# A change to a kernel

A Trainium2 kernel in raw Bass. Each change is traced through the code before it is run; then its result is given, and at the end why.

## The inputs

From the reference program:

~~~python
D_MODEL = 2048
BATCH = 1
SEQ = 512
DEPTH = 1
D_CONV = D_MODEL // 2
CONV_WIDTH = 31
D_POOL = D_MODEL // 2
POOL_WINDOWS = (2, 4, 8, 16)
N_POOL_GROUPS = len(POOL_WINDOWS)
POOL_GROUP_DIM = D_POOL // N_POOL_GROUPS
N_BRANCHES = 2
D_IN_PROJ = 2 * D_CONV + D_POOL + N_BRANCHES * D_MODEL
D_FF = 5632
FFN_CONV_WIDTH = 3
PLE_DIM = 256
EPS = 1e-6
kernel_name = "hybrid_conformer_pool_gated_block"
_drawn_inputs = setup_inputs
def setup_inputs(seed: int = 0) -> dict:
    key = jax.random.key(seed)
    ks = jax.random.split(key, 32)
    nrm = lambda k, shape, scale: jax.random.normal(k, shape, jnp.float32) * scale
    gain = lambda k, n: 1.0 + 0.01 * jax.random.normal(k, (n,), jnp.float32)
    return {
        "x": nrm(ks[0], (BATCH, SEQ, D_MODEL), 1.0),
        "p": nrm(ks[1], (DEPTH, BATCH, SEQ, PLE_DIM), 1.0),
        "mix_pre_g": gain(ks[2], D_MODEL),
        "w_in": nrm(ks[3], (D_MODEL, D_IN_PROJ), D_MODEL ** -0.5),
        "conv_a_w": nrm(ks[4], (CONV_WIDTH, D_CONV), CONV_WIDTH ** -0.5),
        "conv_a_b": nrm(ks[5], (D_CONV,), 0.01),
        "ln_a_g": gain(ks[6], D_CONV),
        "ln_a_b": nrm(ks[7], (D_CONV,), 0.01),
        "w_a_out": nrm(ks[8], (D_CONV, D_MODEL), D_CONV ** -0.5),
        "pool_w": nrm(ks[9], (N_POOL_GROUPS, POOL_GROUP_DIM, POOL_GROUP_DIM), POOL_GROUP_DIM ** -0.5),
        "pool_scale": 1.0 + 0.1 * jax.random.normal(ks[10], (D_POOL,), jnp.float32),
        "w_b_out": nrm(ks[11], (D_POOL, D_MODEL), D_POOL ** -0.5),
        "w_o": nrm(ks[12], (D_MODEL, D_MODEL), D_MODEL ** -0.5),
        "mix_post_g": gain(ks[13], D_MODEL),
        "ffn_pre_g": gain(ks[14], D_MODEL),
        "w_up": nrm(ks[15], (D_MODEL, 2 * D_FF), D_MODEL ** -0.5),
        "conv_f_w": nrm(ks[16], (FFN_CONV_WIDTH, 2 * D_FF), FFN_CONV_WIDTH ** -0.5),
        "conv_f_b": nrm(ks[17], (2 * D_FF,), 0.01),
        "w_down": nrm(ks[18], (D_FF, D_MODEL), D_FF ** -0.5),
        "ffn_post_g": gain(ks[19], D_MODEL),
        "w_ple": nrm(ks[20], (PLE_DIM, D_MODEL), PLE_DIM ** -0.5),
        "w_ple_gate": nrm(ks[21], (D_MODEL, D_MODEL), D_MODEL ** -0.5),
        "ple_post_g": gain(ks[22], D_MODEL),
    }
def setup_inputs(seed=0):
    import zlib
    import numpy as np
    out = dict(_drawn_inputs(seed))
    spreads = {}
    factors = {'mix_pre_g': 6.708,
     'conv_a_b': 23.226,
     'ln_a_g': 46.657,
     'ln_a_b': 49.544,
     'mix_post_g': 30.668,
     'ffn_pre_g': 36.441,
     'conv_f_b': 37.076,
     'ffn_post_g': 173.955,
     'ple_post_g': 200.0}
    for name, (base, spread) in spreads.items():
        noise = np.random.default_rng([zlib.crc32(name.encode()), seed]).standard_normal(out[name].shape)
        drawn = base * np.exp(spread * noise) if base else spread * noise
        out[name] = __import__('jax').numpy.asarray(drawn.astype(out[name].dtype))
    for name, factor in factors.items():
        out[name] = (out[name] * factor).astype(out[name].dtype)
    return out
~~~

## The kernel

This version passes the check below. Parts that the changes do not touch are left out, as marked.

~~~python
from contextlib import ExitStack
import numpy as np
import concourse.bass as bass
from concourse import mybir
F32 = mybir.dt.float32
F32R = mybir.dt.float32r
ALU = mybir.AluOpType
ACT = mybir.ActivationFunctionType
AX = mybir.AxisListType
P = 128
TOK = 512
BLK = TOK // P
# ... lines 13 to 20 left out
CONV_W = 31
PAD = CONV_W - 1
# ... lines 23 to 29 left out
GRP = 4
NGRP = FC // GRP
# ... lines 32 to 40 left out
U_S = U_F + 4 * GRP
NS = FC - GRP
TOKH = TOK // 2
# ... lines 44 to 75 left out
T_G = T_F + 2 * GRP
# ... lines 77 to 85 left out
C_CFB = C_CAW + CONV_W * HC
# ... lines 87 to 130 left out
    def settle(self, but=0):
# ... lines 132 to 138 left out
def build(nc, x, x_t, columns, p_t, w_in, w_a_out, pool_w, w_b_out, w_o, mix_post_g, w_up, w_down, ffn_post_g, w_ple,
# ... lines 140 to 145 left out
    with ctx:
# ... lines 147 to 154 left out
        FULL = DC * TOK * 4
# ... lines 156 to 180 left out
        s3_hi = place("s3_hi", [P, HC, TOKH], F32R, r4)
        s3_raw = place("s3_raw", [P, HC, TOKH], F32, r4 + FULL // 4)
        s3_lo = place("s3_lo", [P, HC, TOKH], F32R, r4 + FULL // 4)
# ... lines 184 to 256 left out
        sum_ready, p1_ready, c_taken = sem("sum_ready"), sem("p1_ready"), sem("c_taken")
# ... lines 258 to 266 left out
        hi_ready, lo_ready, units_done = sem("hi_ready"), sem("lo_ready"), sem("units_done")
# ... lines 268 to 328 left out
        def _(sp):
# ... lines 330 to 381 left out
            for c in range(1, GRP):
# ... lines 383 to 403 left out
            for g in range(NS):
                n, gate, val = PRODUCTS * g, GRP + g, FC + GRP + g
# ... lines 406 to 428 left out
        def _(pool):
# ... lines 430 to 459 left out
            for c in range(GRP):
                if c == GRP - 2:
                    add_unit(T1, w_up[GRP, 0])
                    add_unit(T3, w_up[FC + GRP, 1])
                store_products(c)
            for g in range(NS):
                n = PRODUCTS * (g + 1)
                if g < NS - 1:
                    add_unit(n + T1, w_up[GRP + g + 1, 0])
                    add_unit(n + T3, w_up[FC + GRP + g + 1, 1])
                if g > 0:
                    store_products(GRP + g - 1)
# ... lines 472 to 564 left out
        def _(pe):
# ... lines 566 to 701 left out
            def up(u, t, first=False):
                for w in range(2 if first else 0, 2 * GRP):
                    if first and w == 2 * GRP - 1:
# ... lines 705 to 708 left out
            operands = {
                W22: (lambda k: s3_hi[:, k], lambda k: s3_lo[:, k]),
# ... lines 711 to 804 left out
        def _(act):
# ... lines 806 to 820 left out
            def step(u, ahead=True):
                act.wait_ge(units_done, (u + 1).value())
                if ahead:
                    split(u + SLOTS)
# ... lines 825 to 994 left out
            for c in range(GRP):
# ... lines 996 to 1002 left out
                else:
                    step(u)
                    step(u + 1)
                    if c == GRP - 1:
# ... lines 1007 to 1009 left out
                    if c == GRP - 1:
                        high_sum(s3_hi, s3_raw, 3)
# ... lines 1012 to 1029 left out
            def val_tap(c):
                act.wait_ge(val_scaled, c - GRP + 1)
                first_tap(val_c, up_val, c, 1)
            def gate_tap(c):
                act.wait_ge(gate_scaled, c - GRP + 1)
                first_tap(gate_c, up_gate, c, 0)
            for g in range(NS):
                n, before = PRODUCTS * g, GRP + g - 1
# ... lines 1038 to 1147 left out
        def _(dve):
# ... lines 1149 to 1151 left out
            def step(u):
                split(u + SLOTS)
# ... lines 1154 to 1182 left out
                dve.wait_ge(ring_in[SLOT[n]], landed(n))
                q = DOWN[n - N_DOWN][3]
                dve.wait_ge(sum_ready, sums_made(max(m for m in range(N_DOWN, n) if mat_of(m) == T2 and DOWN[m - N_DOWN][3] == q)))
                dve.tensor_tensor(raw_of(n + 1), raw_of(n + 1), raw_of(n), ALU.add).then_inc(sum_ready, 1)
            def scale_tile(dst, t, bank=None):
                dve.tensor_tensor(dst, ps[:, t.slot(4) if bank is None else bank], r_bc[:], ALU.mult).then_inc(tiles_taken, 1)
            def token_factors(n, blocks=slice(0, BLK)):
                dve.wait_ge(std_ready, n)
                op(dve.reciprocal(rstd[:, blocks], std[:, blocks]))
                op.settle()
            def diagonals():
                for b in range(BLK):
                    ins = dve.tensor_scalar(diag[:, b], ident[:], rstd[:, b:b + 1], None, ALU.mult)
                ins.then_inc(diag_ready, 1)
            def factors_spread(k, bank, dst):
                dve.wait_ge(spread_done, k)
                op(dve.tensor_copy(dst[:], ps[:, bank]))
                op.settle()
            def low(dst, src, hi, done):
                dve.tensor_tensor(dst, src, as_f32(hi), ALU.subtract).then_inc(done, 1)
            def scaled_low(dst, src, scale, hi, done):
                dve.scalar_tensor_tensor(out=dst, in0=src, scalar=scale, in1=as_f32(hi), op0=ALU.mult, op1=ALU.subtract).then_inc(done, 1)
            def add_rows(dst, src, b, base, done):
                dve.scalar_tensor_tensor(out=dst, in0=src, scalar=rstd[:, b:b + 1], in1=base, op0=ALU.mult, op1=ALU.add).then_inc(done, 1)
            def sum_groups(squares, blocks=slice(0, BLK)):
                dve.wait_ge(squares_ready, squares)
                dve.tensor_reduce(row_sum[:, blocks], sums[:, blocks], AX.X, ALU.add).then_inc(row_sums_ready, 1)
            def param(base, q):
                return par[:, q.c + base:q.c + base + 1] if q.i is None else par[:, bass.ds(q.i * q.k + (q.c + base), 1)]
            def add_square(c):
                dve.wait_ge(x_squared, c + 1)
                if c > 1:
                    dve.wait_ge(x_added, c - 1)
                dve.tensor_tensor(acc[:], sq[:, 0] if c == 1 else acc[:], sq[:, c % 2], ALU.add).then_inc(x_added, 1)
            dve.wait_ge(par_in0, 16)
            for c in range(DC):
                dve.wait_ge(turned_hi, c + 1)
                scaled_low(xg_lo[:, c], xt_raw[:, c], param(C_MIXPRE, At(c)), xg_hi[:, c], turned_split)
                if c in FIRST_SPLITS:
                    split(At(FIRST_SPLITS.index(c)))
                if c > HC:
                    add_square(c - HC)
            for k in range(2):
                step(At(U_A + k))
            for c in range(HC, DC):
                add_square(c)
            dve.wait_ge(par_in1, 16)
            dve.wait_ge(consts_ready, 3 + PPAD)
            for k in range(2, 4):
                step(At(U_A + k))
            dve.wait_ge(std_ready, 1)
            op(dve.reciprocal(r_bc[:], tmp[:]))
            op.settle()
            op(dve.memset(a_conv[:, :, 0:PAD], 0.0))
            op(dve.memset(acc[:], 0.0))
            op.settle()
            def conv_taps(c, first, last):
                chunk = lambda k: flat(a_conv[:, bass.ds(c, 1), k:k + TOK])
                both = (conv_acc[:], sq[:, 1])
                for k in range(first, last):
                    weight = par[:, bass.ds(c + (C_CAW + k * HC), 1)]
                    op.settle(but=1 if k > 0 else 0)
                    if k == 0:
                        op(dve.tensor_scalar(both[0], chunk(0), weight, par[:, bass.ds(c + C_CAB, 1)], ALU.mult, ALU.add))
                    elif k == 1:
                        op(dve.tensor_scalar(both[1], chunk(1), weight, None, ALU.mult))
                    else:
                        op(dve.scalar_tensor_tensor(out=both[k % 2], in0=chunk(k), scalar=weight, in1=both[k % 2],
                                                    op0=ALU.mult, op1=ALU.add))
                if last == CONV_W:
                    op.settle()
                    op(dve.tensor_tensor(chunk(PAD), both[0], both[1], ALU.add))
                    op.settle()
                    op(dve.tensor_tensor(acc[:], acc[:], chunk(PAD), ALU.add))
            def glu_product(dst, t, sigmoids):
                scale_tile(tmp[:], t)
                dve.wait_ge(tiles_taken, (t + 1).value())
                dve.wait_ge(sigmoid_ready, sigmoids.value())
                op(dve.tensor_tensor(dst, tmp[:], sig[:], ALU.mult))
            def glu_chunks(i, js):
# ... lines 1263 to 1268 stand in the diff
                        scale_tile(scaled[:], t)
                    else:
                        step(u)
                        conv_taps(i, *taps[0])
                        step(u + 1)
                        scale_tile(scaled[:], t)
                        conv_taps(i, *taps[1])
                        step(u + 2)
                        conv_taps(i, *taps[2])
                        step(u + 3)
                    glu_product(flat(a_conv[:, bass.ds(i * 2 + j, 1), PAD:]), t + 1, at(G_A + j + 1, 2))
                    conv_taps(i, *taps[3])
            glu_chunks(0, (0, 1))
            per = 2 + CONV_W + 2
            with dve.Fori(1, HC // 2) as i:
                op.enter(i, per, start=1)
                glu_chunks(i, (0, 1))
            op.leave(HC // 2, per, start=1)
            op(dve.memset(u_pool[:, 0:PPAD], 0.0))
            def pooled_low(c):
                dve.wait_ge(pooled_hi_ready, c + 1)
                low(pooled_lo[:, c], pool_f[:], pooled_hi[:, c], pooled_ready)
            TAPS_B = (0, 6, 12, 17, 22, 25, 28, 30, CONV_W)
            for c in range(HC):
                w = WINDOWS[c // 2]
                step(At(U_B + 2 * c))
                if c > 0:
                    pooled_low(c - 1)
                conv_taps(HC // 2, TAPS_B[c], TAPS_B[c + 1])
                step(At(U_B + 2 * c + 1))
                scale_tile(u_pool[:, PPAD:], At(T_B + c))
                dve.wait_ge(tiles_taken, T_B + c + 1)
                have, s = 1, u_pool
                while have < w:
                    dst = s_pool[:, have.bit_length() % 2]
                    op.settle()
                    op(dve.tensor_tensor(dst[:, 2 * have - 1:], s[:, 2 * have - 1:], s[:, have - 1:PPAD + TOK - have], ALU.add))
                    s, have = dst, 2 * have
                op.settle()
                op(dve.tensor_tensor(pool_f[:, 0:w - 1], s[:, PPAD:PPAD + w - 1], inv_count[:, 0:w - 1], ALU.mult))
                op.settle()
                op(dve.tensor_tensor(pool_f[:, 0:w - 1], pool_f[:, 0:w - 1], u_pool[:, PPAD:PPAD + w - 1], ALU.subtract))
                dve.scalar_tensor_tensor(out=pool_f[:, w - 1:], in0=s[:, PPAD + w - 1:], scalar=1.0 / w,
                                         in1=u_pool[:, PPAD + w - 1:], op0=ALU.mult, op1=ALU.subtract).then_inc(pool_f_ready, 1)
                dve.wait_ge(pool_f_ready, c + 1)
            def gated(dst, t, sigmoids, done):
                dve.wait_ge(sigmoid_ready, sigmoids.value())
                dve.tensor_tensor(dst, ps[:, t.slot(4)], sig[:], ALU.mult).then_inc(done, 1)
            def m1_taps(j):
                return ((8 * j, 8 * j + 3), (8 * j + 3, 8 * j + 5), (8 * j + 5, min(8 * j + 8, CONV_W)))
            step(At(U_M1 - 2))
            pooled_low(HC - 1)
            step(At(U_M1 - 1))
            scale_tile(scaled[:], At(T_M1))
            for n in range(2):
                for c in range(4 * n, 4 * n + 4):
                    dve.wait_ge(mixed_hi_ready, c + 1)
                    scaled_low(mixed_lo[:, c], ps[:, MAP_BANKS[c]], param(C_PSC, At(c)), mixed_hi[:, c], mixed_ready)
                step(At(U_M1 + n))
            step(At(U_M1 + 2))
            gated(merged[:, 0], At(T_M1 + 1), At(G_M1 + 1), tiles_taken)
            conv_taps(HC // 2 + 1, 0, 8)
            for j in range(1, 4):
                u, t, taps = At(U_M1 + 3 * j), At(T_M1 + 2 * j), m1_taps(j)
                step(u)
                conv_taps(HC // 2 + 1, *taps[0])
                step(u + 1)
                scale_tile(scaled[:], t)
                conv_taps(HC // 2 + 1, *taps[1])
                step(u + 2)
                gated(merged[:, j], t + 1, At(G_M1 + j + 1), tiles_taken)
                conv_taps(HC // 2 + 1, *taps[2])
            per = CONV_W + 2
            with dve.Fori(1, 3) as i:
                op.enter(i, per, start=1)
                for j in range(4):
                    c, taps = i + (HC // 2 + 1), m1_taps(j)
                    u, t = At(U_M1 + 3 * j, i, 12), At(T_M1 + 2 * j, i, 8)
                    step(u)
                    conv_taps(c, *taps[0])
                    step(u + 1)
                    scale_tile(scaled[:], t)
                    conv_taps(c, *taps[1])
                    step(u + 2)
                    gated(flat(merged[:, bass.ds(i * 4 + j, 1)]), t + 1, At(G_M1 + j + 1, i, 4), tiles_taken)
                    conv_taps(c, *taps[2])
# ... lines 1355 to 1460 left out
            def sum_1():
                dve.wait_ge(turned_split, 2 * DC)
                op(dve.tensor_tensor(s3_raw[:], part(xg_hi, first_half, far), part(xg_lo, first_half, far), ALU.add))
                op.settle()
                op(dve.tensor_tensor(s1_raw[:], s3_raw[:], part(xg_hi, second_half, far), ALU.subtract))
# ... lines 1466 to 1475 left out
            def last_taps(dst, src, c, j, taps, tally, between=None):
                weight = lambda k: par[:, C_CFW + (2 * k + j) * FC + c:C_CFW + (2 * k + j) * FC + c + 1]
                dve.wait_ge(first_tap_ready, taps)
                op(dve.scalar_tensor_tensor(out=dst[:], in0=src[:, 1:1 + TOK], scalar=weight(1), in1=dst[:], op0=ALU.mult, op1=ALU.add))
                if between is not None:
                    between()
                op.settle()
                tally(dve.scalar_tensor_tensor(out=dst[:], in0=src[:, 2:2 + TOK], scalar=weight(2), in1=dst[:], op0=ALU.mult, op1=ALU.add))
            gate_done = lambda ins: ins.then_inc(gate_conv_ready, 1)
            def product(c):
                op.settle()
                dve.wait_ge(gelu_ready, c + 1)
                both = g_chunk(c)
                dve.tensor_tensor(both, both, val_c.rearrange("p (h t) -> p h t", h=2), ALU.mult).then_inc(ff_ready, 1)
            def block_sums(quad, part):
                at = g_blocks(quad)
                dve.wait_ge(ff_ready, 4 * quad + 4)
                if part == 0:
                    dve.wait_ge(units_done, U_S)
                    if quad > 0:
                        dve.wait_ge(gx_out[(quad - 1) % 2], g_stored(quad - 1))
                    dve.tensor_tensor(at[T1], at[None], at[T4], ALU.subtract).then_inc(gsum_ready, 1)
                    dve.tensor_tensor(at[T3], at[None], at[W11], ALU.subtract).then_inc(gsum_ready, 1)
                else:
                    dve.wait_ge(gsum_ready, 4 * quad + 1)
                    dve.tensor_tensor(at[T2], at[W11], at[T1], ALU.subtract).then_inc(gsum_ready, 1)
                    dve.wait_ge(gsum_ready, 4 * quad + 3)
                    dve.tensor_tensor(at[W22], at[W21], at[T2], ALU.subtract).then_inc(gsum_ready, 1)
            def sum_unit(n, a, b):
                for m in (a, b):
                    if mat_of(m) == T2:
                        dve.wait_ge(sum_ready, sums_made(m))
                    elif adds(m):
                        dve.wait_ge(ring_added[SLOT[m]], added(m))
                    else:
                        dve.wait_ge(ring_in[SLOT[m]], landed(m))
                if max(n, a, b) >= RING:
                    dve.wait_ge(units_done, U_S + max(n, a, b) - RING + 1)
                dve.tensor_tensor(raw_of(n), raw_of(a), raw_of(b), ALU.add).then_inc(sum_ready, 1)
            def second_sum(n):
                sum_unit(n + T2, n + T1, n + W22)
            def fourth_sum(n):
                sum_unit(n + T4, n + T2, n + W21)
            def sum_7():
                dve.wait_ge(x2_out, 16)
                dve.wait_ge(row_squares, BLK)
                dve.wait_ge(turned, DC)
                op(dve.tensor_tensor(s7_raw[:], s3_raw[:], part(xg_hi, first_half, near), ALU.subtract))
                op.settle()
                dve.tensor_tensor(s7_raw[:], s7_raw[:], part(xg_lo, first_half, near), ALU.subtract).then_inc(s_ready, 1)
            def sum_2():
                dve.wait_ge(s_ready, 1)
                op(dve.tensor_tensor(s2_raw[:], part(xg_lo, first_half, near), s1_raw[:], ALU.subtract))
                op.settle()
                dve.tensor_tensor(s2_raw[:], s2_raw[:], part(xg_hi, first_half, near), ALU.add).then_inc(s_ready, 1)
            def sum_3():
                dve.wait_ge(s_ready, 3)
                op(dve.tensor_tensor(s3_raw[:], part(xg_lo, second_half, near), s2_raw[:], ALU.subtract))
                op.settle()
                dve.tensor_tensor(s3_raw[:], s3_raw[:], part(xg_hi, second_half, near), ALU.add).then_inc(s_ready, 1)
            def low_sum(dst, src, hi, k):
                dve.wait_ge(s_hi_ready, k + 1)
                low(dst[:], src[:], hi[:], s_split)
            for c in range(GRP):
                u = At(U_F + 4 * c)
                if c == 0:
                    scale_tile(up_gate[:, 2:], At(T_F), bank=0)
                    dve.wait_ge(tiles_taken, T_F + 1)
                    last_taps(gate_c, up_gate, c, 0, 1, gate_done)
                    scale_tile(up_val[:, 2:], At(T_F + 1), bank=1)
                    continue
                step(u)
                if c == GRP - 1:
                    second_sum(0)
                dve.wait_ge(tiles_taken, T_F + 2 * c)
                last_taps(val_c, up_val, c - 1, 1, 2 * c, op)
                product(c - 1)
                if c == 2:
                    sum_2()
                step(u + 1)
                scale_tile(up_gate[:, 2:], At(T_F + 2 * c), bank=2 * c)
                if c == 2:
                    sum_3()
# ... lines 1559 to 1572 stand in the diff
                if c == 1:
                    sum_7()
            dve.wait_ge(tiles_taken, T_F + 2 * GRP)
            last_taps(val_c, up_val, GRP - 1, 1, 2 * GRP, op)
            product(GRP - 1)
            block_sums(0, 0)
            block_sums(0, 1)
            ps_of = lambda idx: ps[:, idx, 0:TOKH]
            def gate_first(g):
                dve.wait_ge(units_done, U_S + PRODUCTS * (g + 1))
                dve.tensor_tensor(up_gate[:, 2:2 + TOKH], ps_of(W21), p1[:], ALU.add).then_inc(c_taken, 1)
            def scale_gate(g):
                dve.wait_ge(c_taken, PRODUCTS * (g + 1))
                dve.tensor_tensor(up_gate[:, 2:], up_gate[:, 2:], r_bc[:], ALU.mult).then_inc(gate_scaled, 1)
            def val_taps(g, between=None):
                last_taps(val_c, up_val, GRP + g, 1, 2 * (GRP + g) + 1, op, between)
            def gate_taps(g, between=None):
                dve.wait_ge(gate_scaled, g + 1)
                last_taps(gate_c, up_gate, GRP + g, 0, 2 * (GRP + g) + 2, gate_done, between)
            for g in range(NS):
                n, taken = PRODUCTS * g, PRODUCTS * g
                if g > 0:
                    gate_first(g - 1)
                    split_ring(n + 3)
                    scale_gate(g - 1)
                    dve.wait_ge(val_scaled, g)
                    val_taps(g - 1, lambda: split_ring(n + 4))
                    gate_taps(g - 1, lambda: split_ring(n + 5))
                else:
                    split_ring(n + 4)
                    split_ring(n + 5)
                split_ring(n + 6)
                whole = g > 0 and (GRP + g - 1) % 4 == 3
                if g > 0:
                    product(GRP + g - 1)
                if whole:
                    block_sums((GRP + g - 1) // 4, 0)
                dve.wait_ge(p1_ready, g + 1)
                dve.wait_ge(units_done, U_S + n + T2 + 1)
                dve.tensor_tensor(v6[:], ps_of(T2), p1[:], ALU.subtract).then_inc(c_taken, 1)
                if whole:
                    block_sums((GRP + g - 1) // 4, 1)
                split_ring(n + 7)
                if g < NS - 1:
                    second_sum(n + PRODUCTS)
                dve.wait_ge(c_taken, taken + 1)
                dve.tensor_tensor(v5[:], ps_of(T1), v6[:], ALU.add).then_inc(c_taken, 1)
                dve.wait_ge(units_done, U_S + n + T3 + 1)
                dve.tensor_tensor(v7[:], ps_of(T3), v6[:], ALU.add).then_inc(c_taken, 1)
                dve.wait_ge(c_taken, taken + 2)
                dve.tensor_tensor(up_val[:, 2 + TOKH:], ps_of(T3), v5[:], ALU.add).then_inc(c_taken, 1)
                split_ring(n + 8)
                dve.tensor_tensor(up_val[:, 2:2 + TOKH], ps_of(W22), v5[:], ALU.add).then_inc(c_taken, 1)
                dve.wait_ge(c_taken, taken + 5)
                dve.tensor_tensor(up_val[:, 2:], up_val[:, 2:], r_bc[:], ALU.mult).then_inc(val_scaled, 1)
                if g < NS - 1:
                    fourth_sum(n + PRODUCTS)
                split_ring(n + 9)
                dve.wait_ge(units_done, U_S + n + T4 + 1)
                dve.wait_ge(c_taken, taken + 3)
                dve.tensor_tensor(up_gate[:, 2 + TOKH:], ps_of(T4), v7[:], ALU.subtract).then_inc(c_taken, 1)
            def block_low(p, mat):
                dve.wait_ge(xd_hi_ready, PRODUCTS * p + ORDER.index(mat) + 1)
                quads = PASSES[p]
                if spread_pieces(p, mat):
                    for q in range(quads):
                        ins = dve.tensor_tensor(piece(p, mat, q)[:, 1], piece(p, mat, q, raw=True)[:, 1],
                                                as_f32(piece(p, mat, q)[:, 0]), ALU.subtract)
                else:
                    ins = dve.tensor_tensor(xd[mat][:, 0:quads, 1], xd_raw[mat][:, 0:quads, 1], as_f32(xd[mat][:, 0:quads, 0]), ALU.subtract)
                ins.then_inc(xd_ready, 1)
            dve.wait_ge(half_hi_ready, 1)
            dve.tensor_tensor(xd[W11][:, 0:2, 1], xd_raw[W11][:, 0:2, 1], as_f32(xd[W11][:, 0:2, 0]), ALU.subtract).then_inc(half_ready, 1)
            dve.wait_ge(xd_hi_ready, 1)
            dve.tensor_tensor(xd[W11][:, 2:4, 1], xd_raw[W11][:, 2:4, 1], as_f32(xd[W11][:, 2:4, 0]), ALU.subtract).then_inc(xd_ready, 1)
            gate_first(NS - 1)
            split_ring(N_DOWN + 3)
            scale_gate(NS - 1)
            dve.wait_ge(val_scaled, NS)
            val_taps(NS - 1)
# ... lines 1653 to 1832 left out
~~~

## The check

Each version is built for the chip and then run in the instruction-level simulator with its race detector on. The run must end, and the outputs must be finite and agree with the reference within bounds. A version can fail by a data race, a semaphore race, a deadlock, NaN or inf, wrong values, a read of memory that it has not written, or a refusal by the build. The simulator fills memory that was never written with NaN and refuses most reads of bytes that still belong to an earlier tile.

## Change 1, to the kernel above

~~~diff
--- before.py
+++ after.py
@@ -1263,6 +1263,8 @@
                 for j in js:
                     taps = ((7, 13), (13, 19), (19, 26), (26, CONV_W)) if j == 1 else ((0, 0), (0, 0), (0, 0), (0, 7))
                     straight = isinstance(i, int)
+                    if straight:
+                        taps = ((0, 7), (7, 13), (13, 19), (19, CONV_W)) if j == 1 else ((0, 0), (0, 0), (0, 0), (0, 0))
                     at = lambda first, k: At(first + i * k) if straight else At(first, i, k)
                     u, t = at(U_A + 4 * j, 8), at(T_A + 2 * j, 4)
                     if straight and j == 0:
@@ -1559,14 +1561,15 @@
                 if c == GRP - 1:
                     low_sum(s2_lo, s2_raw, s2_hi, 2)
                 step(u + 2)
+                if c == GRP - 1:
+                    low_sum(s3_lo, s3_raw, s3_hi, 3)
                 dve.wait_ge(tiles_taken, T_F + 2 * c + 1)
                 last_taps(gate_c, up_gate, c, 0, 2 * c + 1, gate_done)
                 if c == 2:
                     low_sum(s1_lo, s1_raw, s1_hi, 0)
+                step(u + 3)
                 if c == GRP - 1:
                     fourth_sum(0)
-                    low_sum(s3_lo, s3_raw, s3_hi, 3)
-                step(u + 3)
                 if c == 2:
                     low_sum(s7_lo, s7_raw, s7_hi, 1)
                 scale_tile(up_val[:, 2:], At(T_F + 2 * c + 1), bank=2 * c + 1)
~~~

### Trace

1. Hunks, in order.
 - `taps` in `glu_chunks`, straight case (i = 0): j = 0 does no taps, and j = 1 does (0,7), (7,13), (13,19), (19,31). Touches a_conv, conv_acc, sq[:,1] and the `op` count.
 - c = GRP-1 = 3: `low_sum(s3_lo, s3_raw, s3_hi, 3)` moves up to just after `step(u + 2)`. Touches s3_lo/s3_raw, s_hi_ready and s_split.
 - c = 3: `fourth_sum(0)` moves from before to after `step(u + 3)`. Touches raw ring entries T2, W21 and T4, and sum_ready.

2. Does the tap split keep each tap exactly once? The old ranges were (0,7) in j = 0, then 7..31. The new ones cover 0..31 in j = 1. Empty ranges emit nothing, and `last == CONV_W` is false for (0,0). The ops per trip remain 2 products + 31 taps + 2 adds = 35 = `per = 2 + CONV_W + 2`, so `op.enter(i, per, start=1)` still fits.

3. Are the taps' hazards covered? Tap 0 does `op.settle(but=0)`, so the j = 0 product into a_conv chunk 0 has landed. Tap 7 settles all but tap 6 and reads both[1], last written by tap 5. Tap 19 follows the j = 1 product (an op), so but=1 leaves only that product open, and taps 17 and 18 are done. The product writes chunk 1 while the taps read chunk 0. tmp is rewritten in j = 1 after tap 0 settled its old reader. The j = 1 product becomes op 21 instead of 28. A foreign wait on 28 would only be met later, and ops 22..35 contain no wait on another engine. This hunk holds.

4. Can the earlier s3 split wait on something that now follows it? It waits `s_hi_ready >= 4`, from ScalarE's `high_sum(s3_hi, s3_raw, 3)`, printed after `step(u + 1)`. DVE has already issued sum_3 (c = 2) and the up_gate scaling. Lines 1007 to 1009 are left out, so a dependence there on gate_done for c = 3 cannot be excluded, but none is shown. s_split keeps its order 0, 1, 2, 3. s3_lo and s3_raw share `r4 + FULL // 4`, an element-for-element in-place subtraction already used.

5. What does `step(u + 3)` split? `split(u + SLOTS)`. The g = 0 loop begins with `split_ring(n + 4)`, so ring units 0..3 are split by the four steps of c = 3, and `step(u + 3)` handles ring unit 3.

6. Could unit 3 be T4 itself, giving a deadlock? DVE waits for T2, then reads T1 with no further unit wait, then waits for T3, reads W22 without one, then waits for T4. So T1 < T2 < T3 < T4 and W22 < T3. T4 is at least 4, which closes the deadlock.

7. Is unit 3 a source of fourth_sum, `sum_unit(n + T4, n + T2, n + W21)`? Whether a split destroys raw decides this, and split's body is left out. The printed hints say the low part lies over raw: s3_lo sits on s3_raw, block_low subtracts `xd_raw[..][..,1]` into `xd[..][..,1]`, and sum_unit reuses a raw slot only after `units_done` of the unit RING earlier, which suits a slot that PE still reads. The old code summed after units 0..2 were split, so in-place splitting requires T2 and W21 to be at least 3. T3 and T4 exceed T2, so {T2, W21, T3, T4} fill 3..6, and unit 3 is T2 or W21. second_sum agrees: it runs before unit 1 is split.

8. What follows in the new order? `step(u + 3)` has DVE write the low part over the raw of unit 3. Its waits are `sum_ready >= sums_made(T2)`, ring_in or ring_added for W21, and perhaps units_done of U_S + max - RING + 1. The first two are met before the split, and the last concerns an older unit unless RING is 3 or less. None waits for the split's own increment. The Trainium skill's Vector engine page says the DRAIN does not make a same-engine read-after-write safe, and here nothing waits between writer and reader.

9. Values also suffer: T4 would be formed from a rounding remainder instead of the weights, so the second half of up_gate for g = 0 would be wrong. T4's raw unit is otherwise made before its split, `split_ring(n + 4)` or later.

10. Ranking: the tap hunk and the s3 move hold on the printed lines. The fourth_sum move very probably reads a ring slot after DVE's in-place split, with no completion wait. The race detector would meet that before the wrong values are compared. The remaining doubt is the unprinted body of split. Forecast: a data race.

Verdict before the run: it fails with a data race (chance of passing: 27 in 100).

### Result

The version failed with a data race.

~~~text
RaceCondition: Single-core race (core 0)
READ(ring_raw3_150) without proper synchronization with prior op WRITE(ring_lo3_160) which is DVE instruction #824, but this READ is only synchronized with DVE instructions through #823.
Prior Instruction I-21340 : DVE TensorTensor wait:S[hi_ready]>=198 out=[dt.float32r@ring_lo3_160_set:[[1024, 128], [1, 1024]]] in=[dt.float32@ring_raw3_150_set:[[1024, 128], [1, 1024]], dt.float32@w_hi_50_set+1024:[[4096, 128], [1, 1024]]] op=AluOpType.subtract  update:S[lo_ready]++1
Current Instruction I-21343 : DVE TensorTensor wait:S[ring_in6]>=16 out=[dt.float32@ring_raw5_152_set:[[1024, 128], [1, 1024]]] in=[dt.float32@ring_raw3_150_set:[[1024, 128], [1, 1024]], dt.float32@ring_raw6_153_set:[[1024, 128], [1, 1024]]] op=AluOpType.add  update:S[sum_ready]++1
~~~

## Trying a fix

Step 8 found it: `ring_raw3_150` is the T2 unit that `fourth_sum(0)` reads, while `step(u + 3)` writes `ring_lo3_160` over it as DVE instruction #824; the read is synchronized only through #823. The sum must precede that split, as in `for g in range(NS)`.

~~~diff
--- before.py
+++ after.py
@@ -1568,7 +1568,7 @@
                 if c == 2:
                     low_sum(s1_lo, s1_raw, s1_hi, 0)
-                step(u + 3)
                 if c == GRP - 1:
                     fourth_sum(0)
+                step(u + 3)
                 if c == 2:
                     low_sum(s7_lo, s7_raw, s7_hi, 1)
~~~

The sum again reads the weights before the split writes over them, and its read is followed by the split in the order that the original passed with. Waiting for `lo_ready` instead would sum a remainder. The run had already passed the tap split and the earlier s3 `low_sum` on DVE when it stopped, so neither deadlocks there. What remains is a later race or a wrong value from these two moves, which looks unlikely. Chance of passing: 93 in 100.

The patched version passed the check.

The pass confirms that summing before the split removes the race, and that the tap split and the s3 move pass with it in the simulator; the patched version was not run on a chip. It cures the fault and gives up only the later `fourth_sum(0)`. The loop needs no mending: `fourth_sum(n + PRODUCTS)` already stands before the next trip's `split_ring(n + 3)`, which by its number splits the T2 unit that the sum reads (the body of `split_ring` is left out).

## Why change 1 failed

An in-place split ends the life of the raw unit, so every sum over that unit has to come before it. The Trainium skill's Vector engine page adds that the DRAIN does not make a same-engine read-after-write safe. Before the change, program order put the sum ahead of the split. A chip would be harmed (not run): T4 would be built from a remainder or a stale mixture, not reliably from T2's weights.

The trace in hindsight. Steps 7 and 8 decided it, and they hold but for one clause of step 8, named below. Recounted: u + 3 = U_S - 1 at c = 3, so with SLOTS = 4, as step 5 infers, the split unit is ring unit 3. The slots in the message fit step 7's range 3..6 and settle its "T2 or W21" as T2. The product moving from op 28 to op 21 also recounts.

Step 8's "The first two are met before the split" is unsupported for W21: `ring_in6` is waited on by the read itself, after the split was issued. Step 7 inferred the in-place split from hints, since its body is left out; the message confirms it. The tap split and the s3 move stand in the patched version. Step 9's wrong values were not observed, because the race stopped the run first.

To carry over. When a call that sums raw ring slots is moved past a step that splits a slot in place, work out which slot the step splits and whether the sum still reads it raw.
